# A change to a kernel

A Trainium2 kernel in raw Bass. Each change is traced through the code before it is run; then its result is given, and at the end why.

## The inputs

From the reference program:

~~~python
D_MODEL = 1024
BATCH = 1
SEQ = 256
DEPTH = 2
CHUNK = 64
Q_BLOCK = 128
PLE_DIM = 256
MLA_HEADS = 16
MLA_Q_LORA = D_MODEL // 2
MLA_KV_LORA = D_MODEL // 4
MLA_NOPE = 128
MLA_ROPE = 64
MLA_V = 128
ROPE_THETA = 10000.0
GLA_HEADS = 4
GLA_QK = D_MODEL // 2
GLA_VD = D_MODEL
GLA_DK = GLA_QK // GLA_HEADS
GLA_DV = GLA_VD // GLA_HEADS
GLA_GATE_RANK = 16
GLA_TAU = 16.0
D_FF = 2816
CONV_W = 3
N_MLA = (DEPTH + 1) // 2
N_GLA = DEPTH // 2
DN_ALPHA = (2 * DEPTH) ** 0.25
DN_BETA = (8 * DEPTH) ** -0.25
EPS = 1e-5
NEG_INF = -1e30
N_META = 16
N_A = DEPTH // 2
N_B = DEPTH - N_A
N_HEADS = 8
HEAD_DIM = D_MODEL // N_HEADS
CONV_WIDTH = 3
BLOCK = 128
PAD = (-N_META) % BLOCK
LN_EPS = 1e-5
DEEPNORM_ALPHA = (2 * DEPTH) ** 0.25
DEEPNORM_BETA = (8 * DEPTH) ** -0.25
NEG_INF_2 = -1e30
_drawn_inputs = setup_inputs
def setup_inputs(seed=0):
    out = dict(first_inputs(seed))
    for name, value in second_inputs(seed + 1).items():
        if name != "x":
            out[name + "_2"] = value
    return out
def setup_inputs(seed=0):
    import zlib
    import numpy as np
    out = dict(_drawn_inputs(seed))
    spreads = {}
    factors = {'mla_q_norm': 8.0,
     'mla_kv_norm': 8.0,
     'mla_w_uk': 2.784,
     'gla_b_a': 5.992,
     'gla_o_norm': 33.534,
     'ln1_g': 3.667,
     'ln1_b': 3.928,
     'ln2_g': 3.893,
     'ln2_b': 3.982,
     'ffn_conv_b': 8.0,
     'ple_b_gate': 54.844,
     'f_bias_2': 60.552}
    for name, (base, spread) in spreads.items():
        noise = np.random.default_rng([zlib.crc32(name.encode()), seed]).standard_normal(out[name].shape)
        drawn = base * np.exp(spread * noise) if base else spread * noise
        out[name] = __import__('jax').numpy.asarray(drawn.astype(out[name].dtype))
    for name, factor in factors.items():
        out[name] = (out[name] * factor).astype(out[name].dtype)
    return out
~~~

## The kernel

This version passes the check below. Parts that the changes do not touch are left out, as marked.

~~~python
from contextlib import ExitStack
import numpy as np
import concourse.bass as bass
from concourse import mybir
F32 = mybir.dt.float32
F32R = mybir.dt.float32r
I32 = mybir.dt.int32
ALU = mybir.AluOpType
ACT = mybir.ActivationFunctionType
AX_X = mybir.AxisListType.X
P = 128
D = 1024
KD = D // P
SEQ = 256
META = 16
T = META + SEQ
TOK = slice(META, T)
# ... lines 18 to 20 left out
BANKS = 4
SLOTS = 7
AHEAD = 4
CHUNK = 64
ALPHA = 4 ** 0.25
EPS = 1e-5
NEG = -1e30
# ... lines 28 to 33 left out
PHASES = [("mla_in", 7)]
# ... lines 35 to 42 left out
BASE = {}
UNITS = 0
for _name, _n in PHASES:
    BASE[_name] = UNITS
    UNITS += _n
LN = {"mla": 0, "ffn0": 1, "gla": 2, "ffn1": 3, "ffn2": 4, "conv": 5, "ffn3": 6, "ffn4": 7, "att": 8, "ffn5": 9}
# ... lines 49 to 57 left out
CONV_FFNS = (0, 1)
# ... lines 59 to 68 left out
CCOL = {}
# ... lines 70 to 73 left out
def token_blocks(cw):
    if cw.start:
        return [(META, P), (META + P, P)]
    return [(0, 96), (88, 96), (176, 96)]
def ffn_cols(f):
    return slice(0, T) if f in (2, 3) else TOK
def build(nc, stream, xT, metaT, pT, pos, params, consts, causal, wa2, out):
    ctx = ExitStack()
    with ctx:
        def sb(name, shape, dt=F32):
            return ctx.enter_context(nc.sbuf_tensor(name, shape, dt))
        def sem(name):
            return ctx.enter_context(nc.semaphore(name))
# ... lines 87 to 102 left out
        acc1 = sb("acc1", [P, T])
        acc2 = sb("acc2", [P, T])
        par = sb("par", [P, NPAR])
        con = sb("con", [P, NCON])
        ones = sb("ones", [P, P])
# ... lines 108 to 111 left out
        ps = ctx.enter_context(nc.psum_tensor("ps", [P, 8, 512], F32))
# ... lines 113 to 119 left out
        ident = con[:, CCOL["ident"]:CCOL["ident"] + P]
# ... lines 121 to 127 left out
        sq = view(work, 6016, KD, T)
# ... lines 129 to 132 left out
        c_sq = view(work, 0, 6, SEQ)
# ... lines 134 to 183 left out
        row_mean = cols[:, 20:23]
        row_var = cols[:, 24:27]
# ... lines 186 to 189 left out
        w_lo_ready = sem("w_lo_ready")
        unit_done = sem("unit_done")
# ... lines 192 to 200 left out
        dve_step = sem("dve_step")
        pool_step = sem("pool_step")
        y_ready = sem("y_ready")
        sq_ready = sem("sq_ready")
        sums_ready = sem("sums_ready")
        stats_ready = sem("stats_ready")
        mean_ready = sem("mean_ready")
        rstd_ready = sem("rstd_ready")
        mean_spread = sem("mean_spread")
        rstd_spread = sem("rstd_spread")
# ... lines 211 to 214 left out
        x_ready = sem("x_ready")
        rope_arg = sem("rope_arg")
        rope_tab = sem("rope_tab")
# ... lines 218 to 223 stand in the diff
        c_spread = sem("c_spread_rstd")
# ... lines 225 to 249 left out
        pp_copied = sem("pp_copied")
# ... lines 251 to 292 left out
        cq_ready = sem("cq_ready")
# ... lines 294 to 299 stand in the diff
            for i in range(n):
                body(base + i, (base + i) % BANKS, i, i // 2, i % BANKS)
        block = ctx.enter_context(nc.Block())
        @block.sync
        def _(sp):
# ... lines 305 to 307 left out
            sp.dma_start(x[:, :, TOK], xT.rearrange("(k p) t -> p k t", p=P)).then_inc(in_x, 16)
            for u in range(SLOTS):
                load(u)
            for u in range(SLOTS, UNITS):
                sp.wait_ge(unit_done, u - SLOTS + 1)
                load(u)
            for n in range(KD):
                sp.wait_ge(x_ready, 9 * (KD - 2) + n + 1)
                sp.dma_start(out[n * P:(n + 1) * P, :], x[:, n, TOK]).then_inc(out_done, 16)
            sp.wait_ge(out_done, 16 * KD)
        @block.scalar
        def _(act):
# ... lines 320 to 323 left out
            def hi_next(u):
                hi(u + AHEAD)
            steps = [0]
            def link(ins):
                steps[0] += 1
                ins.then_inc(act_step, 1)
                act.wait_ge(act_step, steps[0])
            def squares(k, tiles, cols):
                for n in tiles:
                    act.wait_ge(y_ready, KD * k + n + 1)
                    nc.scalar.activation(sq[:, n, cols], y[:, n, cols], ACT.Square).then_inc(sq_ready, 1)
            cell = [0]
            def spare(func):
                at = cell[0]
                cell[0] += 1
                nc.scalar.activation(idle[0:1, at:at + 1], ones1[0:1, 0:1], func)
            def warm(func):
# ... lines 341 to 352 stand in the diff
                        nc.scalar.activation(a_hi[:, n, cw], y[:, n, cw], ACT.Identity, scale=pcol("ln_g", KD * k + n),
                                             bias=pcol("ln_b", KD * k + n)).then_inc(x_hi_ready, 1)
            def exponentials(a, w0, w1, sm):
                at = 4 * (a % 2)
                act.wait_ge(maxed, a + 1)
                for b, part in ((0, slice(0, w0)), (1, slice(w0, w0 + w1))):
                    nc.scalar.activation(sm[:, a % 2, part], sm[:, a % 2, part], ACT.Exp,
                                         bias=cols[:, at + b:at + b + 1],
                                         accum_out=cols[:, at + 2 + b:at + 3 + b]).then_inc(exped, 1)
# ... lines 362 to 375 left out
            def ffn(f):
# ... lines 377 to 379 left out
                def up(u, slot, i, j, r):
                    jb = r // 2
                    if conv:
                        act.wait_ge(unit_done, u + 1)
                        tap, done = ((f_tg, gate_tap), (f_tu, up_tap))[r % 2]
                        nc.scalar.activation(tap[:, jb, 0:n_cols], ps[:, slot, 0:n_cols], ACT.Identity,
                                             scale=par[:, bass.ds(COL["conv_w"] + (3 * f + 2) * 2 * NF + i, 1)],
                                             bias=par[:, bass.ds(COL["conv_b"] + f * 2 * NF + i, 1)]).then_inc(done, 1)
# ... lines 388 to 392 left out
                    else:
                        hi_next(u)
                        if r % 2 == 0:
                            act.wait_ge(unit_done, u + 1)
                            nc.scalar.activation(f_act[:, jb, 0:n_cols], ps[:, slot, 0:n_cols], ACT.Silu).then_inc(gated, 1)
# ... lines 398 to 401 left out
                def down(u, slot, i, j, r):
# ... lines 403 to 422 stand in the diff
                    slot = (u + n) % BANKS
                    act.wait_ge(unit_done, u + n + 1)
                    nc.scalar.activation(f_act[:, n % 2, 0:SEQ], ps[:, slot, 0:SEQ], ACT.Sigmoid,
# ... lines 426 to 436 left out
            def plain(phase, k, cw, per=1):
# ... lines 438 to 446 stand in the diff
            act.dma_start(con[:, :], consts).then_inc(in_con, 16)
# ... lines 448 to 459 left out
            act.wait_ge(rope_arg, 1)
# ... lines 461 to 466 stand in the diff
                if n < 6:
                    nc.scalar.activation(c_raw[:, n, :], ps[:, (u + n) % BANKS, 0:SEQ], ACT.Copy).then_inc(c_copied, 1)
# ... lines 469 to 481 stand in the diff
                    if what == "v":
                        for t in range(2):
                            exponentials(8 * half + t, 128, 256, sm_m)
                    for i in range(n):
                        u = BASE[f"{phase}{half}"] + i
                        slot = u % BANKS
# ... lines 488 to 491 left out
                        elif what == "qr":
                            nc.scalar.activation(qr_raw[:, 2 * i:2 * i + 2, :].rearrange("p a b -> p (a b)"),
                                                 ps[:, slot, :], ACT.Copy).then_inc(qr_copied, 1)
                        elif what == "kn":
                            for b, bank in enumerate((slot, 6 + i)):
                                nc.scalar.activation(
                                    kn[:, 4 * i + 2 * b:4 * i + 2 * b + 2, :].rearrange("p a b -> p (a b)"),
                                    ps[:, bank, :], ACT.Copy).then_inc(k_copied, 1)
                        else:
                            for m, bank in enumerate((slot, 6 + i)):
                                nc.scalar.activation(vm[:, m, 512 * i:512 * i + 512], ps[:, bank, :],
# ... lines 503 to 508 stand in the diff
            ffn(0)
            projected(0, 0)
            layer_norm(LN["ffn0"], TOK)
            projected(0, 1)
            embedding(0)
            act.dma_start(g_wa2[0:32, :], wa2).then_inc(in_wa2, 16)
            u = BASE["gla_a"]
            act.wait_ge(unit_done, u + 1)
            nc.scalar.activation(g_aT[0:32, :], ps[0:32, u % BANKS, 0:SEQ], ACT.Identity,
# ... lines 518 to 570 left out
            for b in range(2):
# ... lines 572 to 578 left out
                nc.scalar.activation(g_var[:, two, :], g_var[:, two, :], ACT.Sqrt).then_inc(go_std, 1)
# ... lines 580 to 583 left out
            layer_norm(LN["gla"], TOK)
            load_p(1)
            ffn(1)
            projected(1, 0)
            layer_norm(LN["ffn1"], TOK)
            projected(1, 1)
            embedding(1)
            ffn(2)
            layer_norm(LN["ffn2"], slice(0, T))
            for i in range(24):
                u, n = BASE["conv_in"] + i, i // 3
                act.wait_ge(unit_done, u + 1)
                if i % 3 == 0:
                    nc.scalar.activation(f_tg[:, n % 2, :], ps[:, u % BANKS, 0:T], ACT.Copy).then_inc(cg_copied, 1)
# ... lines 598 to 635 left out
            for i in range(-2, 9):
# ... lines 637 to 648 left out
                if i + 5 < 8:
# ... lines 650 to 658 stand in the diff
            ffn(5)
            layer_norm(LN["ffn5"], TOK)
        @block.gpsimd
        def _(pool):
            steps = [0]
            def sums(k, tiles, cw):
                for n in range(1, tiles):
                    pool.wait_ge(y_ready, KD * k + n + 1)
                    pool.wait_ge(sq_ready, KD * k + n + 1)
                    last = n == tiles - 1
                    for acc, src in ((acc1, y), (acc2, sq)):
                        first = src[:, 0, cw] if n == 1 else acc[:, cw]
                        ins = nc.gpsimd.tensor_tensor(acc[:, cw], first, src[:, n, cw], ALU.add)
                        ins.then_inc(sums_ready if last else pool_step, 1)
# ... lines 673 to 678 stand in the diff
                    for t in range(8):
# ... lines 680 to 686 stand in the diff
                if u < UNITS:
# ... lines 688 to 690 left out
            def lo_next(u):
                lo(u + AHEAD)
            steps = [0]
            def link(*ins):
                steps[0] += 1
                ins[-1].then_inc(dve_step, 1)
                dve.wait_ge(dve_step, steps[0])
            def residual(k, n, bank, cw):
                nc.vector.scalar_tensor_tensor(y[:, n, cw], x[:, n, cw], ALPHA, ps[:, bank, 0:cw.stop - cw.start],
                                               ALU.mult, ALU.add).then_inc(y_ready, 1)
            def layer_norm(k, cw, split):
                n_cols = cw.stop - cw.start
                blocks, rows = len(token_blocks(cw)), token_blocks(cw)[0][1]
                mean, spread = row_mean[0:rows, 0:blocks], row_var[0:rows, 0:blocks]
                dve.wait_ge(stats_ready, k + 1)
                nc.vector.tensor_scalar(mean, ps[0:rows, 6, 0:blocks], 1.0 / D, None, ALU.mult).then_inc(mean_ready, 1)
                dve.wait_ge(mean_ready, k + 1)
                link(nc.vector.tensor_tensor(spread, mean, mean, ALU.mult))
                link(nc.vector.scalar_tensor_tensor(spread, ps[0:rows, 6, 4:4 + blocks], 1.0 / D, spread, ALU.mult, ALU.subtract))
                nc.vector.tensor_scalar(spread, spread, 0.0, EPS, ALU.max, ALU.add).then_inc(var_ready, 1)
                def less_mean(n):
# ... lines 712 to 740 stand in the diff
                a = first + t
                at, bank = 4 * (a % 2), 4 + a % 2
# ... lines 743 to 776 left out
            def ffn(f):
# ... lines 778 to 814 left out
                def down(u, slot, i, j, r):
# ... lines 816 to 826 left out
                if conv:
                    split_p(f)
                for half in range(2):
                    last = BASE[f"down{f}"] + 11 * half + 10
                    each_unit(f"down{f}", down, 10, 11 * half)
                    for n in range(4):
# ... lines 833 to 841 stand in the diff
                nc.vector.tensor_tensor(mask_c[:, t, 144:416], ps[:, 4 + t % 4, 0:T], mask_a[:, 144:416], ALU.add).then_inc(mask_ready, 1)
            def embedding(l):
                lo_next(BASE[f"proj{l}"] + 1)
                dve.wait_ge(pp_copied, 4 * (l + 1))
                u = BASE[f"gate{l}"]
                for n in range(KD):
                    dve.wait_ge(sig_ready, KD * l + n + 1)
                    link(nc.vector.tensor_tensor(f_act[:, n % 2, 0:SEQ], f_act[:, n % 2, 0:SEQ], pp[:, n, :], ALU.mult))
                    nc.vector.tensor_tensor(x[:, n, TOK], x[:, n, TOK], f_act[:, n % 2, 0:SEQ], ALU.add).then_inc(px_ready, 1)
# ... lines 851 to 868 left out
            def plain(phase, k, cw, per=1):
                n_units = dict(PHASES)[phase]
                early = 3 if per == 1 else 0
                for i in range(early):
                    lo_next(BASE[phase] + i)
# ... lines 874 to 883 stand in the diff
# ... lines 884 to 913 left out
# ... lines 914 to 920 stand in the diff
            nc.vector.tensor_scalar(row_c[:, 2:4], ps[:, 6, 2:4], 1.0 / 256, EPS, ALU.mult, ALU.add).then_inc(c_var, 1)
# ... lines 922 to 924 left out
            for n in range(7):
# ... lines 926 to 929 left out
                if n > 0:
# ... lines 931 to 936 stand in the diff
# ... lines 937 to 939 left out
            nc.vector.tensor_tensor(krm[0:64, 0, :], kr_raw[0:64, :], qr_t[0:64, 0, :], ALU.add).then_inc(kr_ready, 1)
            nc.vector.tensor_tensor(krm[64:P, 1, :], kr_raw[64:P, :], qr_t[64:P, 0, :], ALU.add).then_inc(kr_ready, 1)
            for half in range(2):
# ... lines 943 to 946 left out
                for i in range(2):
                    dve.wait_ge(qr_swapped, 2 * half + i + 1)
                    for n in (2 * i, 2 * i + 1):
                        at = (n % 2) * SEQ
                        nc.vector.tensor_tensor(qr_t[:, n, :], ps[:, 4 + i, at:at + SEQ], sinT, ALU.mult)
                        link(nc.vector.tensor_tensor(qr[:, n, :], qr_raw[:, n, :], cosT, ALU.mult))
                        nc.vector.tensor_tensor(qr[:, n, :], qr[:, n, :], qr_t[:, n, :], ALU.add).then_inc(qr_ready, 1)
# ... lines 954 to 957 left out
                for i in range(2):
                    lo_next(BASE[f"mla_v{half}"] + i)
                attention(8 * half, 8, H_SPLIT["mla"] + 8 * half, 8 * half, 128, 256, sm_m, mask_m, True)
            plain("mla_o", LN["mla"], TOK, 2)
            layer_norm(LN["mla"], TOK, "ln0")
            ffn(0)
            lo_next(BASE["proj0"])
            layer_norm(LN["ffn0"], TOK, "ln1")
            embedding(0)
            for i in range(5):
                lo_next(BASE["gla_a"] + i)
# ... lines 969 to 1025 left out
                                            ALU.subtract).then_inc(h_split, 1)
            plain("gla_o", LN["gla"], TOK)
            layer_norm(LN["gla"], TOK, "ln2")
            ffn(1)
            lo_next(BASE["proj1"])
            layer_norm(LN["ffn1"], TOK, "ln3")
            embedding(1)
            ffn(2)
            layer_norm(LN["ffn2"], slice(0, T), "ln4")
# ... lines 1035 to 1088 left out
            u = BASE["att_o"]
            for i in range(4):
                dve.wait_ge(unit_done, u + 2 * (i // 2) + 2)
                nc.vector.scalar_tensor_tensor(y[:, i, TOK], x[:, i, TOK], ALPHA, ps[:, i // 2, (i % 2) * SEQ:(i % 2 + 1) * SEQ],
# ... lines 1093 to 1101 stand in the diff
        @block.tensor
        def _(pe):
            def three(dst, wh, wl, xh, xl, first, last):
                nc.tensor.matmul(dst, wh, xh, start=first, stop=False, skip_group_check=True)
# ... lines 1106 to 1109 left out
            def keep_busy(n, bank=5):
                for _ in range(n):
                    nc.tensor.matmul(ps[:, bank, 0:P], ones[:, :], ones[:, :], start=True, stop=True, skip_group_check=True)
# ... lines 1113 to 1120 left out
            def opening(phase, cw, src_hi, src_lo, split, count, n_units):
                base = BASE[phase]
                pe.wait_ge(w_lo_ready, base + n_units)
                for k in range(KD):
                    pe.wait_ge(split, count + k + 1)
                    for u in range(base, base + n_units):
                        ins = three(ps[:, u % BANKS, 0:cw.stop - cw.start], *tile(u, k), src_hi[:, k, cw],
                                    src_lo[:, k, cw], k == 0, k == KD - 1)
                        if k == KD - 1:
                            ins.then_inc(unit_done, 1)
# ... lines 1131 to 1166 stand in the diff
                    pe.wait_ge(mask_ready, t - 3)
                nc.tensor.matmul(ps[:, 4 + t % 4, 0:T], ident[0:8, t:t + 1].to_broadcast([8, P]), neg_c[0:8, :],
                                 start=True, stop=True, skip_group_check=True).then_inc(q_spread, 1)
# ... lines 1170 to 1175 left out
            def ffn(f, src_hi, src_lo, x_stage):
# ... lines 1177 to 1189 left out
                for half in range(2):
                    bank = 4 * (1 - half)
                    def down(u, slot, i, j, r):
# ... lines 1193 to 1204 left out
                    for kk in range(2):
                        for q in range(4):
                            ins = three(ps[:, bank + q, 0:n_cols], *tile(u, 4 * kk + q), h_hi[:, kk, cw],
                                        h_lo[:, kk, cw], kk == 0, False)
                    ins.then_inc(unit_done, 1)
                    closing = (1, 3)[half]
                    each_unit(f"down{f}", down, 10 - closing, 11 * half + 1)
                    u += 11 - closing
                    pe.wait_ge(w_lo_ready, u + closing)
                    pe.wait_ge(h_split, base + NF)
                    for q in range(4):
                        for v in range(closing):
                            for kk in range(2):
                                k = NF - 2 * (closing - v) + kk
                                ins = three(ps[:, bank + q, 0:n_cols], *tile(u + v, 4 * kk + q), h_hi[:, k, cw],
                                            h_lo[:, k, cw], False, v == closing - 1 and kk == 1)
                            if q == 3:
# ... lines 1222 to 1246 stand in the diff
                    pe.wait_ge(turned_sb, a + 1)
# ... lines 1248 to 1250 left out
                    nc.tensor.matmul(ps[:, a % 2, 0:SEQ], v0, pt[:, a % 2, 0:SEQ], start=True, stop=False,
                                     skip_group_check=True)
                    ins = nc.tensor.matmul(ps[:, a % 2, P:SEQ], v1, pt[:, a % 2, SEQ:384], start=False, stop=True,
                                           skip_group_check=True)
# ... lines 1255 to 1269 left out
                mix(n_heads - 1)
# ... lines 1271 to 1282 stand in the diff
            nc.tensor.matmul(ps[:, 7, 0:SEQ], swap, kr_raw, start=True, stop=True).then_inc(kr_swapped, 1)
            keep_busy(2)
# ... lines 1285 to 1290 left out
            for half in range(2):
                pe.wait_ge(c_split, 4)
                if half:
                    pe.wait_ge(h_split, H_SPLIT["mla"] + 8)
# ... lines 1295 to 1340 left out
                for i in range(2):
                    u = BASE[f"mla_v{half}"] + i
                    pe.wait_ge(w_lo_ready, u + 1)
                    for m in range(2):
                        tokens = slice(META + m * P, META + (m + 1) * P)
# ... lines 1346 to 1354 left out
            pe.wait_ge(h_split, H_SPLIT["ffn0"])
            def mla_o(u, slot, i, j, r):
                second = r % 2
                pe.wait_ge(w_lo_ready, u + 1)
                for k in range(8):
                    ins = three(ps[:, (slot - second) % BANKS, 0:SEQ], *tile(u, k), h_hi[:, 8 * second + k, TOK],
# ... lines 1361 to 1372 stand in the diff
            pe.wait_ge(x_split, X_SPLIT["ln2"])
            whole(TOK, b_hi, b_lo)(BASE["gla_a"], BASE["gla_a"] % BANKS, 0, 0, 0)
            def by_token(phase, i, first_bank):
                u = BASE[phase] + i
                slot = u % BANKS
                pe.wait_ge(w_lo_ready, u + 1)
                for kk in range(2):
                    k = 2 * (i % 4) + kk
                    for m in range(2):
                        tokens = slice(META + m * P, META + (m + 1) * P)
# ... lines 1383 to 1416 left out
            for n in range(8):
# ... lines 1418 to 1429 left out
                else:
# ... lines 1431 to 1433 left out
                    for t in range(8):
                        ins = nc.tensor.matmul(ps[:, 6 + c % 2, t * CHUNK:(t + 1) * CHUNK],
                                               g_S[:, t // 2, (t % 2) * P:(t % 2 + 1) * P],
                                               g_q[:, t // 2, CHUNK * c:CHUNK * (c + 1)], start=True, stop=True,
                                               skip_group_check=True)
# ... lines 1439 to 1443 left out
            for b in range(2):
                for bank, src in ((4 + b, g_o), (6 + b, g_osq)):
                    for hd in (0, 1):
                        for v in range(2):
                            ins = nc.tensor.matmul(ps[:, bank, hd * 256:(hd + 1) * 256], ones[:, :],
                                                   src[:, 4 * b + 2 * hd + v, :], start=v == 0, stop=v == 1,
                                                   skip_group_check=True)
                ins.then_inc(go_sums, 1)
# ... lines 1452 to 1470 stand in the diff
                if n >= 2:
                    pe.wait_ge(vs_copied, 2 * (n - 1))
                for at, first, rows in ((0, 0, META), (P, META, P), (2 * P, META + P, P)):
# ... lines 1474 to 1482 left out
            whole(slice(0, T), a_hi, a_lo)(u, u % BANKS, 0, 0, 0)
# ... lines 1484 to 1490 stand in the diff
                pe.wait_ge(x_split, X_SPLIT["ln7"] + k + 1)
# ... lines 1492 to 1558 left out
            pe.wait_ge(h_split, H_SPLIT["ffn5"])
            for n in range(4, 8):
                pe.wait_ge(w_lo_ready, u_o + n + 1)
# ... lines 1562 to 1570 stand in the diff
def _units(tiles):
# ... lines 1572 to 1583 left out
    for half in (slice(0, 8), slice(8, 16)):
# ... lines 1585 to 1656 left out
    first = np.where(np.arange(META + P)[None, :] <= META + q, 0.0, NEG)
    second = np.where(np.arange(T)[None, :] <= META + P + q, 0.0, NEG)
# ... lines 1659 to 1685 left out
~~~

## The check

Each version is built for the chip and then run in the instruction-level simulator with its race detector on. The run must end, and the outputs must be finite and agree with the reference within bounds. A version can fail by a data race, a semaphore race, a deadlock, NaN or inf, wrong values, a read of memory that it has not written, or a refusal by the build. The simulator fills memory that was never written with NaN and refuses most reads of bytes that still belong to an earlier tile.

## Change 1, to the kernel above

~~~diff
--- before.py
+++ after.py
@@ -218,6 +218,7 @@
         mla_mask = sem("mla_mask")
         c_copied = sem("c_copied")
         c_sums = sem("c_sums")
+        c_pooled = sem("c_pooled")
         c_var = sem("c_var")
         c_std = sem("c_std")
         c_rstd = sem("c_rstd")
@@ -294,6 +295,7 @@
         cq_copied = sem("cq_copied")
         aq_copied = sem("aq_copied")
         cols_of = {name: slice(0, T) if name in ("ffn2", "conv", "ffn3") else TOK for name in LN}
+        pooled_of = {name: 8 if name in ("ffn0", "ffn1") else 7 for name in LN}
         def each_unit(phase, body, n=None, first=0):
             n = n or dict(PHASES)[phase]
             base = BASE[phase] + first
@@ -341,12 +343,11 @@
                 spare(func)
             def layer_norm(k, cw):
                 blocks, rows = len(token_blocks(cw)), token_blocks(cw)[0][1]
-                warm(ACT.Sqrt)
                 act.wait_ge(var_ready, k + 1)
                 nc.scalar.activation(row_var[0:rows, 0:blocks], row_var[0:rows, 0:blocks], ACT.Sqrt).then_inc(std_ready, 1)
                 for n in range(KD):
                     act.wait_ge(normed, KD * k + n + 1)
-                    if k == 9 or n >= 2:
+                    if k == 9 or n >= 1:
                         nc.scalar.activation(x[:, n, cw], y[:, n, cw], ACT.Identity, scale=pcol("ln_g", KD * k + n),
                                              bias=pcol("ln_b", KD * k + n)).then_inc(x_ready, 1)
                     if k < 9:
@@ -403,20 +404,26 @@
                     hi_next(u)
                 warm(ACT.Gelu_apprx_tanh if conv else ACT.Silu)
                 each_unit(f"up{f}", up)
+                warm(ACT.Sqrt)
                 if conv:
                     split_p(f)
-                for half in range(2):
-                    last = BASE[f"down{f}"] + 11 * half + 10
-                    each_unit(f"down{f}", down, 10, 11 * half)
-                    squares(LN[f"ffn{f}"], range(4 * half, 4 * half + 4), cw)
-                    hi_next(last)
+                k = LN[f"ffn{f}"]
+                each_unit(f"down{f}", down, 10)
+                squares(k, range(4), cw)
+                hi_next(BASE[f"down{f}"] + 10)
+                each_unit(f"down{f}", down, 10, 11)
+                squares(k, (4, 5), cw)
+                hi_next(BASE[f"down{f}"] + 21)
+                squares(k, (6, 7), cw)
             def projected(l, i):
                 u = BASE[f"proj{l}"] + i
                 act.wait_ge(unit_done, u + 1)
                 for b in range(2):
                     two = pp[:, 4 * i + 2 * b:4 * i + 2 * b + 2, :].rearrange("p a b -> p (a b)")
                     nc.scalar.activation(two, ps[:, 4 + b, :], ACT.Copy).then_inc(pp_copied, 1)
-                hi_next(u)
+                if i:
+                    hi_next(u - 1)
+                    hi_next(u)
             def embedding(l):
                 u = BASE[f"gate{l}"]
                 for n in range(KD):
@@ -438,9 +445,12 @@
                 early = 3 if per == 1 else 0
                 for i in range(early):
                     hi_next(BASE[phase] + i)
-                for i in range(dict(PHASES)[phase]):
-                    if i >= early:
+                last = dict(PHASES)[phase] - 1
+                for i in range(last + 1):
+                    if early <= i < last or i == last and per > 1:
                         hi_next(BASE[phase] + i)
+                    if i == last - 1 and per == 1:
+                        hi_next(BASE[phase] + last)
                     if i % per == per - 1:
                         squares(k, [i // per], cw)
             act.dma_start(par[:, :], params).then_inc(in_par, 16)
@@ -461,6 +471,7 @@
             nc.scalar.activation(sinT, sinT, ACT.Sin).then_inc(rope_tab, 1)
             nc.scalar.activation(cosT, cosT, ACT.Sin).then_inc(rope_tab, 1)
             act.wait_ge(zeroed, 2)
+            warm(ACT.Sqrt)
             u = BASE["mla_in"]
             for n in range(7):
                 act.wait_ge(unit_done, u + n + 1)
@@ -469,13 +480,14 @@
                     nc.scalar.activation(c_sq[:, n, :], ps[:, (u + n) % BANKS, 0:SEQ], ACT.Square).then_inc(c_copied, 1)
                 else:
                     nc.scalar.activation(kr_raw, ps[:, (u + n) % BANKS, 0:SEQ], ACT.Copy).then_inc(c_copied, 1)
-                hi_next(u + n)
-            warm(ACT.Sqrt)
+                if n < 6:
+                    hi_next(u + n)
             act.wait_ge(c_var, 2)
             nc.scalar.activation(row_c, row_c, ACT.Sqrt).then_inc(c_std, 1)
             for n in range(6):
                 act.wait_ge(c_normed, n + 1)
                 nc.scalar.activation(b_hi[:, n, TOK], c_raw[:, n, :], ACT.Copy).then_inc(c_hi, 1)
+            hi_next(u + 6)
             for half in range(2):
                 warm(ACT.Exp)
                 for phase, n, what in (("mla_qn", 4, "qn"), ("mla_qr", 2, "qr"), ("mla_kn", 2, "kn"), ("mla_v", 2, "v")):
@@ -503,6 +515,7 @@
                                                      ACT.Copy).then_inc(v_copied, 1)
                         hi_next(u)
                 attention(8 * half, 8, 8 * half, 128, 256, sm_m, pt_m)
+            warm(ACT.Sqrt)
             plain("mla_o", LN["mla"], TOK, 2)
             layer_norm(LN["mla"], TOK)
             load_p(0)
@@ -650,9 +663,13 @@
                     query(i + 5)
                 if 3 <= i < 6:
                     hi_next(BASE["att_o"] + i - 3)
+            warm(ACT.Sqrt)
             squares(LN["att"], range(4), TOK)
             for i in range(3, 8):
-                hi_next(BASE["att_o"] + i)
+                if i < 7:
+                    hi_next(BASE["att_o"] + i)
+                if i == 6:
+                    hi_next(BASE["att_o"] + 7)
                 if i >= 4:
                     squares(LN["att"], [i], TOK)
             layer_norm(LN["att"], TOK)
@@ -673,6 +690,15 @@
                     if not last:
                         steps[0] += 2
                         pool.wait_ge(pool_step, steps[0])
+            for acc, first, last in ((acc1, 0, 4), (acc2, 4, 6)):
+                for n in range(first + 1, last):
+                    pool.wait_ge(c_copied, 2 * n + 2)
+                    before = c_sq[:, first, :] if n == first + 1 else acc[:, TOK]
+                    ins = nc.gpsimd.tensor_tensor(acc[:, TOK], before, c_sq[:, n, :], ALU.add)
+                    ins.then_inc(c_pooled if n == last - 1 else pool_step, 1)
+                    if n < last - 1:
+                        steps[0] += 1
+                        pool.wait_ge(pool_step, steps[0])
             for name, k in LN.items():
                 if name == "gla":
                     pool.wait_ge(go_sq, 2)
@@ -680,7 +706,7 @@
                         if t % 4 == 0:
                             pool.wait_ge(go_mean, t // 2 + 1)
                         nc.gpsimd.tensor_tensor(g_o[:, t, :], g_o[:, t, :], g_mu[:, t // 2, :], ALU.subtract).then_inc(go_sub, 1)
-                sums(k, 6, cols_of[name])
+                sums(k, pooled_of[name], cols_of[name])
         @block.vector
         def _(dve):
             def lo(u):
@@ -712,29 +738,30 @@
                     steps[0] += 1
                     nc.vector.tensor_tensor(y[:, n, cw], y[:, n, cw], ps[:, 7, 0:n_cols], ALU.subtract).then_inc(dve_step, 1)
                     return steps[0]
+                dve.wait_ge(mean_spread, k + 1)
+                lessened = [less_mean(0)]
                 dve.wait_ge(std_ready, k + 1)
                 nc.vector.reciprocal(spread, spread).then_inc(rstd_ready, 1)
-                dve.wait_ge(mean_spread, k + 1)
-                lessened = [less_mean(0), less_mean(1)]
+                lessened += [less_mean(1), less_mean(2)]
                 dve.wait_ge(rstd_spread, k + 1)
-                made = [0, 0]
+                made = 0
                 for n in range(KD + 1):
                     if n < KD:
                         dve.wait_ge(dve_step, lessened[n])
                         nc.vector.tensor_tensor(y[:, n, cw], y[:, n, cw], ps[:, 6, 0:n_cols], ALU.mult).then_inc(normed, 1)
-                    if n < 2 and k < 9:
+                    if n == 0 and k < 9:
                         dve.wait_ge(normed, KD * k + n + 1)
                         steps[0] += 1
-                        made[n] = steps[0]
+                        made = steps[0]
                         nc.vector.tensor_scalar(x[:, n, cw], y[:, n, cw], pcol("ln_g", KD * k + n), pcol("ln_b", KD * k + n),
                                                 ALU.mult, ALU.add).then_inc(dve_step, 1)
-                    if n + 2 < KD:
-                        lessened.append(less_mean(n + 2))
+                    if n + 3 < KD:
+                        lessened.append(less_mean(n + 3))
                     if n >= 1 and k < 9:
                         m = n - 1
                         dve.wait_ge(x_hi_ready, X_SPLIT[split] + m + 1)
-                        if m < 2:
-                            dve.wait_ge(dve_step, made[m])
+                        if m == 0:
+                            dve.wait_ge(dve_step, made)
                         nc.vector.tensor_tensor(a_lo[:, m, cw], x[:, m, cw], a_hi[:, m, cw].bitcast(F32),
                                                 ALU.subtract).then_inc(x_split, 1)
             def masked(t, first, w0, w1, sm, mask, mla):
@@ -833,9 +860,12 @@
                         if n < 3:
                             dve.wait_ge(down_tile, 6 * f + 3 * half + n + 1)
                         else:
+                            if half:
+                                lo_next(last)
                             dve.wait_ge(unit_done, last + 1)
                         residual(LN[f"ffn{f}"], 4 * half + n, 4 * (1 - half) + n, cw)
-                    lo_next(last)
+                    if half == 0:
+                        lo_next(last)
             def head_mask(t):
                 dve.wait_ge(q_spread, t + 1)
                 nc.vector.tensor_tensor(mask_c[:, t, 0:144], ps[:, 4 + t % 4, 0:144], mask_a[:, 0:144], ALU.add)
@@ -874,10 +904,14 @@
                 for i in range(n_units):
                     u = BASE[phase] + i
                     if i % per == per - 1:
+                        ahead = i >= 5
+                        for back in reversed(range(per)):
+                            if ahead:
+                                lo_next(u - back)
                         dve.wait_ge(unit_done, u + 1)
                         residual(k, i // per, (u - per + 1) % BANKS, cw)
                         for back in reversed(range(per)):
-                            if i - back >= early:
+                            if i - back >= early and not ahead:
                                 lo_next(u - back)
             nc.vector.memset(ones[:, :], 1.0).then_inc(zeroed, 1)
             nc.vector.memset(ones1[:, :], 1.0).then_inc(zeroed, 1)
@@ -914,7 +948,7 @@
             nc.vector.tensor_tensor(b_lo[:, :, 0:META], x[:, :, 0:META], b_hi[:, :, 0:META].bitcast(F32),
                                     ALU.subtract).then_inc(meta_lo, 1)
             u = BASE["mla_in"]
-            for n in range(7):
+            for n in range(6):
                 lo_next(u + n)
             dve.wait_ge(c_sums, 1)
             nc.vector.tensor_scalar(row_c[:, 0:2], ps[:, 6, 0:2], 1.0 / 512, EPS, ALU.mult, ALU.add).then_inc(c_var, 1)
@@ -931,6 +965,7 @@
                     dve.wait_ge(c_hi, n)
                     nc.vector.tensor_tensor(b_lo[:, n - 1, TOK], c_raw[:, n - 1, :], b_hi[:, n - 1, TOK].bitcast(F32),
                                             ALU.subtract).then_inc(c_split, 1)
+            lo_next(BASE["mla_in"] + 6)
             dve.wait_ge(kr_swapped, 1)
             dve.wait_ge(c_copied, 13)
             dve.wait_ge(c_split, 6)
@@ -1093,9 +1128,12 @@
                                                ALU.mult, ALU.add).then_inc(y_ready, 1)
             lo_next(u + 3)
             for i in range(4, 8):
+                if i == 7:
+                    lo_next(u + i)
                 dve.wait_ge(unit_done, u + i + 1)
                 residual(LN["att"], i, ATT_O_BANK[i], TOK)
-                lo_next(u + i)
+                if i < 7:
+                    lo_next(u + i)
             layer_norm(LN["att"], TOK, "ln8")
             ffn(5)
             layer_norm(LN["ffn5"], TOK, None)
@@ -1131,36 +1169,40 @@
             def stream_product(phase, cw, src_hi, src_lo, x_stage, n_units=3):
                 opening(phase, cw, src_hi, src_lo, x_split, X_SPLIT[x_stage], n_units)
                 each_unit(phase, whole(cw, src_hi, src_lo), dict(PHASES)[phase] - n_units, n_units)
-            def stats(k, cw, pooled, busy=6):
+            def sums(k, cw, pooled):
                 blocks = token_blocks(cw)
                 rows = blocks[0][1]
+                def column(at_col, src, first=False, last=False):
+                    for j, (at, _) in enumerate(blocks):
+                        ins = nc.tensor.matmul(ps[0:rows, 6, at_col + j:at_col + j + 1], src[:, at:at + rows], ones[:, 0:1],
+                                               start=first and j == 0, stop=last, skip_group_check=True)
+                    return ins
+                pe.wait_ge(sums_ready, 2 * k + 1)
+                ins = column(0, acc1, True, pooled == KD)
+                for n in range(pooled, KD):
+                    pe.wait_ge(y_ready, KD * k + n + 1)
+                    column(0, y[:, n, :], False, n == KD - 1)
                 pe.wait_ge(sums_ready, 2 * k + 2)
-                for col, acc in ((0, acc1), (4, acc2)):
-                    for j, (at, _) in enumerate(blocks):
-                        nc.tensor.matmul(ps[0:rows, 6, col + j:col + j + 1], acc[:, at:at + rows], ones[:, 0:1],
-                                         start=col == 0 and j == 0, stop=False, skip_group_check=True)
+                ins = column(4, acc2, False, pooled == KD)
                 for n in range(pooled, KD):
-                    for col, src, ready in ((0, y, y_ready), (4, sq, sq_ready)):
-                        pe.wait_ge(ready, KD * k + n + 1)
-                        for j, (at, _) in enumerate(blocks):
-                            ins = nc.tensor.matmul(ps[0:rows, 6, col + j:col + j + 1], src[:, n, at:at + rows], ones[:, 0:1],
-                                                   start=False, stop=n == KD - 1, skip_group_check=True)
+                    pe.wait_ge(sq_ready, KD * k + n + 1)
+                    ins = column(4, sq[:, n, :], False, n == KD - 1)
                 ins.then_inc(stats_ready, 1)
-                if busy:
-                    keep_busy(1)
-                def spread(bank, row, ready, done):
-                    pe.wait_ge(ready, k + 1)
-                    for j, (at, _) in enumerate(blocks):
-                        ins = nc.tensor.matmul(ps[:, bank, at - cw.start:at - cw.start + rows],
-                                               row[0:rows, j:j + 1].to_broadcast([rows, P]), ident[0:rows, 0:rows],
-                                               start=True, stop=True, skip_group_check=True)
-                    ins.then_inc(done, 1)
-                spread(7, row_mean, mean_ready, mean_spread)
-                if busy:
-                    keep_busy(3)
-                spread(6, row_var, rstd_ready, rstd_spread)
-                if busy:
-                    keep_busy(busy)
+            def spread(k, cw, bank, row, ready, done):
+                blocks = token_blocks(cw)
+                rows = blocks[0][1]
+                pe.wait_ge(ready, k + 1)
+                for j, (at, _) in enumerate(blocks):
+                    ins = nc.tensor.matmul(ps[:, bank, at - cw.start:at - cw.start + rows],
+                                           row[0:rows, j:j + 1].to_broadcast([rows, P]), ident[0:rows, 0:rows],
+                                           start=True, stop=True, skip_group_check=True)
+                ins.then_inc(done, 1)
+            def stats(k, cw):
+                sums(k, cw, 7)
+                spread(k, cw, 7, row_mean, mean_ready, mean_spread)
+                keep_busy(3)
+                spread(k, cw, 6, row_var, rstd_ready, rstd_spread)
+                keep_busy(6)
             def spread_c(t):
                 pe.wait_ge(c_ready, 1)
                 if t >= 4:
@@ -1222,25 +1264,25 @@
                                 ins.then_inc(unit_done, 1)
                         if q < 3:
                             ins.then_inc(down_tile, 1)
-            def project(l, i):
+            def project(l, i, quarters):
                 u = BASE[f"proj{l}"] + i
-                slot = u % BANKS
                 pe.wait_ge(w_lo_ready, u + 1)
                 pe.wait_ge(p_split, 2 * (l + 1))
                 if i:
-                    pe.wait_ge(pp_copied, 4 * l + 2)
-                for q in range(4):
+                    pe.wait_ge(pp_copied, 4 * l + 1 + quarters[0] // 2)
+                for q in quarters:
                     dst = ps[:, 4 + q // 2, (q % 2) * SEQ:(q % 2 + 1) * SEQ]
                     for k in range(2):
                         ins = three(dst, *tile(u, 2 * q + k), b_hi[:, k, TOK], b_lo[:, k, TOK], k == 0, k == 1)
-                ins.then_inc(unit_done, 1)
+                if q == 3:
+                    ins.then_inc(unit_done, 1)
             def wide(phase, cw, k, h_count):
                 opening(phase, cw, h_hi, h_lo, h_split, h_count - KD, 4)
                 for i in range(4, 8):
                     u = BASE[phase] + i
                     pe.wait_ge(y_ready, KD * k + i - 3)
                     whole(cw, h_hi, h_lo)(u, u % BANKS, i, i // 2, i % BANKS)
-                stats(k, cw, 6)
+                stats(k, cw)
             def attention(first, n_heads, h_base, scores_of, pt, p_of, value):
                 def mix(t):
                     a = first + t
@@ -1271,12 +1313,11 @@
             pe.wait_ge(zeroed, 1)
             keep_busy(20)
             stream_product("mla_in", TOK, a_hi, a_lo, "init", 1)
-            for n in range(6):
-                at = 0 if n < 4 else 2
-                pe.wait_ge(c_copied, 2 * n + 2)
-                for b in range(2):
-                    ins = nc.tensor.matmul(ps[:, 6, at + b:at + b + 1], c_sq[:, n, b * P:(b + 1) * P], ones[:, 0:1],
-                                           start=n == 0 and b == 0, stop=n in (3, 5), skip_group_check=True)
+            for at, acc in ((0, acc1), (2, acc2)):
+                pe.wait_ge(c_pooled, at // 2 + 1)
+                for b, (tokens, _) in enumerate(token_blocks(TOK)):
+                    ins = nc.tensor.matmul(ps[:, 6, at + b:at + b + 1], acc[:, tokens:tokens + P], ones[:, 0:1],
+                                           start=at == 0 and b == 0, stop=True, skip_group_check=True)
             ins.then_inc(c_sums, 1)
             pe.wait_ge(c_copied, 13)
             pe.wait_ge(in_con, 16)
@@ -1361,12 +1402,14 @@
                                 h_lo[:, 8 * second + k, TOK], second == 0 and k == 0, second == 1 and k == 7)
                 ins.then_inc(unit_done, 1)
             each_unit("mla_o", mla_o)
-            stats(LN["mla"], TOK, 6)
+            stats(LN["mla"], TOK)
             ffn(0, a_hi, a_lo, "ln0")
-            project(0, 0)
-            stats(LN["ffn0"], TOK, 6, 0)
-            project(0, 1)
-            keep_busy(12, (BASE["gate0"] + 3) % BANKS)
+            project(0, 0, (0, 1, 2, 3))
+            sums(LN["ffn0"], TOK, 8)
+            project(0, 1, (0, 1))
+            spread(LN["ffn0"], TOK, 7, row_mean, mean_ready, mean_spread)
+            spread(LN["ffn0"], TOK, 6, row_var, rstd_ready, rstd_spread)
+            project(0, 1, (2, 3))
             stream_product("gate0", TOK, a_hi, a_lo, "ln1")
             pe.wait_ge(pp_copied, 4)
             keep_busy(12)
@@ -1452,19 +1495,21 @@
             keep_busy(24, (BASE["gla_o"] + 3) % BANKS)
             wide("gla_o", TOK, LN["gla"], H_SPLIT["ffn1"])
             ffn(1, a_hi, a_lo, "ln2")
-            project(1, 0)
-            stats(LN["ffn1"], TOK, 6, 0)
-            project(1, 1)
-            keep_busy(12, (BASE["gate1"] + 3) % BANKS)
+            project(1, 0, (0, 1, 2, 3))
+            sums(LN["ffn1"], TOK, 8)
+            project(1, 1, (0, 1))
+            spread(LN["ffn1"], TOK, 7, row_mean, mean_ready, mean_spread)
+            spread(LN["ffn1"], TOK, 6, row_var, rstd_ready, rstd_spread)
+            project(1, 1, (2, 3))
             stream_product("gate1", TOK, a_hi, a_lo, "ln3")
             pe.wait_ge(meta_lo, 1)
             ffn(2, b_hi, b_lo, "ple1")
-            stats(LN["ffn2"], slice(0, T), 6)
+            stats(LN["ffn2"], slice(0, T))
             stream_product("conv_in", slice(0, T), a_hi, a_lo, "ln4")
             keep_busy(9)
             wide("conv_out", slice(0, T), LN["conv"], H_SPLIT["ffn3"])
             ffn(3, a_hi, a_lo, "ln5")
-            stats(LN["ffn3"], slice(0, T), 6)
+            stats(LN["ffn3"], slice(0, T))
             stream_product("kv_k", slice(0, T), a_hi, a_lo, "ln6")
             def turn_values(n):
                 pe.wait_ge(vT_copied, n + 1)
@@ -1484,7 +1529,7 @@
             turn_values(7)
             pe.wait_ge(vs_copied, 16)
             ffn(4, a_hi, a_lo, "ln6")
-            stats(LN["ffn4"], TOK, 6)
+            stats(LN["ffn4"], TOK)
             u_q, u_o = BASE["att_q"], BASE["att_o"]
             pe.wait_ge(w_lo_ready, u_q + 3)
             for k in range(KD):
@@ -1562,9 +1607,9 @@
                 for k in range(KD):
                     ins = three(ps[:, ATT_O_BANK[n], 0:SEQ], *tile(u_o + n, k), h_hi[:, k, TOK], h_lo[:, k, TOK], k == 0, k == KD - 1)
                 ins.then_inc(unit_done, 1)
-            stats(LN["att"], TOK, 6)
+            stats(LN["att"], TOK)
             ffn(5, a_hi, a_lo, "ln8")
-            stats(LN["ffn5"], TOK, 6, 0)
+            stats(LN["ffn5"], TOK)
 def _tiles(w):
     k, n = w.shape
     return w.reshape(k // P, P, n // P, P).transpose(2, 0, 1, 3)
~~~

### Trace

1. Hunks in order, without judgement.
 - New semaphore `c_pooled`; new table `pooled_of` (8 for ffn0 and ffn1, else 7).
 - ACT `layer_norm`: `warm(Sqrt)` moves out; ACT makes `x` tiles from n=1.
 - ACT `ffn`: the down half loop is unrolled; `hi_next(down+21)` sits between the squares of tiles (4,5) and (6,7).
 - ACT `projected`: `hi_next(u)` becomes `if i:` `hi_next(u - 1)`, `hi_next(u)`.
 - ACT `plain`, mla_in, mla_o and att: `hi_next` and `warm` move.
 - Pool: sums of `c_sq` into `acc1` and `acc2`, incrementing `c_pooled`; `sums` uses `pooled_of`.
 - DVE `layer_norm`: `less_mean` runs three ahead; only tile 0 of `x` is made on DVE.
 - DVE `ffn`, `plain`, mla_in and att: `lo_next` moves.
 - PE: `stats` splits into `sums` and `spread`; `project` takes quarters; c sums read `acc1` and `acc2`; call sites are rewritten.

2. Pool c sums. Are the bytes written before they are read? ACT gives two `c_copied` increments per tile n<6, so `wait_ge(c_copied, 2*n+2)` covers tile n and all earlier ones. For `acc1`, n=1 and n=2 increment `pool_step` to 1 and 2, each waited on; n=3 increments `c_pooled` to 1. For `acc2`, n=5 adds `c_sq` 4 and 5 and raises `c_pooled` to 2. `steps[0]` leaves at 2, so later `sums` counts continue from the right value. PE waits 1 then 2 and reads columns 16:144 and 144:272, which are exactly TOK. Later Pool writes of `acc1` wait on `y_ready`, which follows later PE work. This closes.

3. PE `sums`. Does the start flag erase a live column? Only the first matmul (column 0, j=0) has `start`. Per the Trainium skill's PSUM page it clears the bits of the whole bank in the quadrants written, so columns 1 and 4 onward overwrite at first touch and accumulate after. With pooled=7, tile 7 of `y` and of `sq` is added; with pooled=8 the loops are empty and `ins` comes from `acc1` then `acc2`. The wait `2*k+1` relies on Pool finishing `acc1` before `acc2`; each Q7 is FIFO by the TensorE page, and an instruction completes on all eight cores. The `sq_ready` wait of Pool is not on a printed line; the change does not alter that loop body.

4. DVE `layer_norm`. `lessened` starts with tile 0, then 1 and 2; trip n appends n+3, so trip 4 appends tile 7 and trips 5 to 7 find their entries. ACT makes `x` from n=1, and DVE makes n=0 and waits `made` at m=0. At k=9 ACT makes all tiles. The counts agree.

5. `project` quarters. Quarters (0,1) use bank 4 and wait `pp_copied` at 4l+1, the first copy; quarters (2,3) use bank 5 and wait 4l+2. `unit_done` rises only after q=3. This is ordered, provided ACT reaches its copies.

6. mla_in. DVE runs `lo_next` for n<6, then the norm loop, then `lo_next(+6)`. ACT runs `hi_next` n<6, the sqrt, six `c_hi`, then `hi_next(u+6)`. Nothing in the norm loop needs the seventh split, so there is no cycle.

7. ffn down, half 1. DVE calls `lo_next(last)` at n=3, after residuals 4, 5 and 6. ACT calls `hi_next(down+21)` after squares 4 and 5, needing only `y_ready` for tiles 4 and 5. Both can proceed; tile 7 follows.

8. mla_o with per=2. At i=5 DVE takes `lo_next(4)`, `lo_next(5)` before residual 2. ACT takes `hi_next(4)`, `hi_next(5)`, then `squares(k,[2])`. ACT's splits precede the squares that need this residual, so there is no cycle here.

9. Now `projected` with i=0. Before, ACT ran `hi_next(proj0)` there, which is `hi(proj0+4)`. Now `if i:` skips it, and the call is made only by `projected(0, 1)`. ACT's printed order is `ffn(0)`, `projected(0, 0)`, `layer_norm(LN["ffn0"], TOK)`, `projected(0, 1)`. So the hi part of unit proj0+4 comes after ACT's whole ffn0 layer norm. Does any DVE call need it earlier?

10. DVE's printed order, which no hunk touches, is `ffn(0)`, `lo_next(BASE["proj0"])`, `layer_norm(LN["ffn0"], TOK, "ln1")`. In DVE `ffn(0)` the last call is `lo_next(last)` with last = down+21, which is `lo(down+25)` = `lo(proj0+3)`. Next is `lo(proj0+4)`. ACT's `ffn(0)` likewise ends its splits at `hi(proj0+3)`. No earlier ACT call makes `hi(proj0+4)`; `load_p(0)` is before `ffn(0)`, and `hi_next(down+21)` is the last split in the unrolled body.

11. Does `lo` wait for `hi`? The bodies of `hi` and `lo` are left out. The low part is the difference between the weight and its high part, as the printed subtractions of `a_hi` and `b_hi` show for the activations, and two of those wait `x_hi_ready` and `c_hi`. A `lo` without such a wait would race with ACT's writes in the passing code, so the wait is implied by data flow.

12. The cycle then: DVE stands at `lo(proj0+4)` awaiting ACT's `hi(proj0+4)`. ACT finishes `projected(0, 0)`, whose `unit_done` comes from `project(0, 0, (0,1,2,3))`, and enters `layer_norm`, standing at `act.wait_ge(var_ready, k + 1)` with k=1, a wait for 2. `var_ready` reaches 2 only in DVE's `layer_norm`, behind `lo_next(proj0)` in the same in-order stream. PE finishes `sums`, may write `project(0, 1, (0, 1))`, then waits `mean_ready` from DVE. Pool finishes its ffn0 sums and waits for `go_sq`. No engine can break it.

13. The same shape recurs for proj1, where DVE again prints `lo_next(BASE["proj1"])` before `layer_norm(LN["ffn1"]...)`. The att changes look matched: ACT makes `hi_next(7)` at i=6 before `squares([6])`, and DVE takes `lo_next(u+7)` before residual 7.

14. Weighing: pool sums, stats and norm changes close. The delayed `hi_next(proj0)` against the unmoved `lo_next(proj0)` forms an ACT and DVE cycle on every schedule, with no earlier fault found. The forecast is a deadlock at the layer norm after the first ffn.

Verdict before the run: it deadlocks (chance of passing: 5 in 100).

### Result

The version failed with a data race.

~~~text
PsumBankConflict: PSUM bank conflict (core 0): PE WRITE(ps) and the earlier DVE READ(ps) both use PSUM bank 3, partitions 0-31, and nothing orders them: the earlier instruction is DVE instruction #225 and engine PE is only synchronized with DVE instructions through #223.
Prior Instruction I-4734 : DVE TensorScalarPtr wait:S[unit_done]>=33 out=[dt.float32@y_set+560:[[2176, 128], [1, 256]]] in=[dt.float32@x_set+560:[[2176, 128], [1, 256]], 1.4142135623730951, dt.float32@ps_set+1536:[[4096, 128], [1, 256]]] op0=AluOpType.mult reverse0=False op1=AluOpType.add reverse1=False apply_transpose=False is_tensor_scalar_addr=False is_scalar_tensor_tensor=True is_tensor_tensor_scan=False negate_second_output=False  update:S[y_ready]++1
Current Instruction I-9094 :  PE Matmult wait:S[w_lo_ready]>=36 out=[dt.float32@ps_set+1536:[[4096, 128], [1, 256]]] in=[dt.float32r@h_hi_set+16:[[5984, 128], [1, 256]], dt.float32r@w_hi_set:[[7168, 128], [1, 128]]] start_tensor_calc=True stop_tensor_calc=False tile_size=(128, 128) tile_position=(0, 0) 
~~~

## Trying a fix

Unit 35's matmul on PE, which waits `w_lo_ready` 36, overwrites bank 3 while DVE #225, the residual waiting `unit_done` 33, may still read it. `mla_o` starts at unit 27, so tile 2 (units 31, 32) and tile 4 (35, 36) share bank 3. Formerly `lo_next(31)`, giving `lo(35)`, followed residual 2; `ahead = i >= 5` puts it first, so count 36 no longer covers that read. Later tiles slip alike. PE needs a `y_ready` wait on the residual two tiles back, as `wide` has; this keeps the early splits. Steps 9 to 13 name another likely fault behind it: DVE's `lo_next(BASE["proj0"])` and its proj1 twin precede the layer norm, while ACT's matching `hi_next` now follows it. Both belong in `embedding`.

~~~diff
--- before.py
+++ after.py
@@ -872,4 +872,5 @@
                 nc.vector.tensor_tensor(mask_c[:, t, 144:416], ps[:, 4 + t % 4, 0:T], mask_a[:, 144:416], ALU.add).then_inc(mask_ready, 1)
             def embedding(l):
+                lo_next(BASE[f"proj{l}"])
                 lo_next(BASE[f"proj{l}"] + 1)
                 dve.wait_ge(pp_copied, 4 * (l + 1))
@@ -997,5 +998,4 @@
             layer_norm(LN["mla"], TOK, "ln0")
             ffn(0)
-            lo_next(BASE["proj0"])
             layer_norm(LN["ffn0"], TOK, "ln1")
             embedding(0)
@@ -1063,5 +1063,4 @@
             layer_norm(LN["gla"], TOK, "ln2")
             ffn(1)
-            lo_next(BASE["proj1"])
             layer_norm(LN["ffn1"], TOK, "ln3")
             embedding(1)
@@ -1396,5 +1395,7 @@
             pe.wait_ge(h_split, H_SPLIT["ffn0"])
             def mla_o(u, slot, i, j, r):
-                second = r % 2
+                second = i % 2
+                if j >= 2 and not second:
+                    pe.wait_ge(y_ready, KD * LN["mla"] + j - 1)
                 pe.wait_ge(w_lo_ready, u + 1)
                 for k in range(8):
~~~

Tile j of `mla_o` now waits `y_ready` j - 1, which counts residual j - 2, the last reader of its bank. DVE's early splits need only older units and ACT calls that precede the matching squares, so no cycle forms. The moved `lo_next` calls keep unit order and meet ACT's `hi_next` after the layer norm; PE needs them first in the gate's opening. The left-out bodies of `lo` and `hi`, and later phases never reached, remain the risk. Chance of passing: 77 in 100.

The patched version failed with a data race.

~~~text
RaceCondition: Single-core race (core 0)
WRITE(x) without proper synchronization with prior op READ(x) that updates out_done to 16, but this WRITE only waited on out_done >= 0. The prior op is SDMA packets on HWDGE queue of SP (qSPDynamicHW) engines 0,1,2,3,4,5,6,7,8,9,10,11,12,13,14,15 (#558 on engine 0).
Prior Instruction I-1163 :  SP DMACopy wait:S[x_ready]>=55 out=[dt.float32@out_set:[[256, 128], [1, 256]]] in=[dt.float32@x_set+16:[[2176, 128], [1, 256]]] queue=qSPDynamicHW mode=Copy oob_is_err=True cce_op=AluOpType.bypass single_packet=False ant_dge_precooked=True  update:S[out_done]+=16
[cut]
~~~

### A second try, on top of the first

The bank conflict is gone, and no deadlock is reported; a fault it hid now shows. SP's first output DMA, waiting `x_ready` 55, reads tile 0 of `x` with nothing ordering a later write of `x` after it; the message is cut before that write is named. The wait is `9 * (KD - 2) + n + 1`: ACT formerly made six tiles in each of nine layer norms, 54 in all. The line `if k == 9 or n >= 1:` makes that seven, or 63. Count 55 thus arrives in the eighth norm, since 7 * 7 = 49, and the DMA reads `x` before the later norms rewrite it. SP's wait must count `9 * (KD - 1)`; returning tile 1 to DVE would undo the change.

~~~diff
--- before.py
+++ after.py
@@ -315,5 +315,5 @@
                 load(u)
             for n in range(KD):
-                sp.wait_ge(x_ready, 9 * (KD - 2) + n + 1)
+                sp.wait_ge(x_ready, 9 * (KD - 1) + n + 1)
                 sp.dma_start(out[n * P:(n + 1) * P, :], x[:, n, TOK]).then_inc(out_done, 16)
             sp.wait_ge(out_done, 16 * KD)
~~~

Nine norms give 63 increments and the last gives eight more, so waits 64 to 71 each name one tile of the final norm, all made by ACT in order; 71 is also the total, so SP cannot hang on it. The early count shows that the run had reached the eighth norm. What remains is the att norm, `ffn(5)` and the last norm, plus any left-out wait on `x_ready`, which would need the same count. Chance of passing: 86 in 100.

The patched version passed the check.

The pass confirms the `y_ready` wait and the new `x_ready` count together; the patched version was not run on a chip. Both restore an order that the change removed, so they cure what the two messages showed. Moving `lo_next(BASE["proj0"])` and its twin rests on the left-out `hi` and `lo`; no run tested it alone, and it gives up DVE's split ahead of those norms. Writing `i % 2` for `r % 2` alters nothing. In `wide` the `y_ready` wait counts the residual four tiles back, not two, because each of its tiles is one unit. Returning tile 1 of `x` to DVE would have undone only that part of the change.

## Why change 1 failed

By the Trainium skill's PSUM page, two engines on one bank and quadrant must be ordered. Before the change `w_lo_ready` carried bank release as well as weight readiness. On a chip an overlap raises `PSUM_COLLISION` and corrupts the read; even without overlap the matmul may overwrite a product before it is read. The second rule is a count's: a wait on `x_ready` must name a number that matches the increments made per norm.

The trace in hindsight. Step 8 holds as far as it goes, but it stops short of the fault. It visited the right lines, "At i=5 DVE takes `lo_next(4)`, `lo_next(5)` before residual 2", but asked only about a cycle and closed with "there is no cycle here". It did not ask what else the wait on `w_lo_ready` held back; the printed `(slot - second) % BANKS` in PE `mla_o`, with no `y_ready` wait beside it, shows the bank's reuse.

Steps 9 to 13 reach a cycle that may be genuine, though the bodies of `lo` and `hi` are not printed. It lies after `mla_o`, where the first run stopped, and both later runs had the two `lo_next` calls moved, so no run tests it. Step 14's forecast passed over the earlier fault.

Step 4's "The counts agree" left SP's output wait uncounted; the second run showed that fault, and step 14's "norm changes close" carries the same miss. Step 3 is also wrong that Pool's `sq_ready` wait is not printed: `pool.wait_ge(sq_ready, KD * k + n + 1)` stands in Pool's `sums`.

To carry over. When a refill or ready signal is moved ahead of a PSUM read, list every wait on that signal and check whether it was also what held back the next write to the same bank. When an engine takes over a tile, recount every wait on the semaphore that its writes raise.
